# A change to a kernel

A Trainium2 kernel in raw Bass. Each change is traced through the code before it is run; then its result is given, and at the end why.

## The inputs

From the reference program:

~~~python
D_MODEL = 2048
BATCH = 1
SEQ = 256
DEPTH = 2
CHUNK = 64
N_MIXERS = 2
N_LAYERS_A = (DEPTH + 1) // 2
N_LAYERS_B = DEPTH // 2
HEAD_DIM = 64
N_Q_HEADS = D_MODEL // HEAD_DIM
N_KV_HEADS = max(4, N_Q_HEADS // 8)
GQA_GROUP = N_Q_HEADS // N_KV_HEADS
WINDOW = 128
WIN_CHUNKS = WINDOW // CHUNK
QKV_WIDTH = (N_Q_HEADS + 2 * N_KV_HEADS) * HEAD_DIM
SGU_CHUNK = 128
SGU_WIDTH = D_MODEL
SGU_GROUPS = 16
SGU_GROUP_DIM = SGU_WIDTH // SGU_GROUPS
D_FF = -(-8 * D_MODEL // (3 * 256)) * 256
N_MOD = 6
EPS = 1e-6
NEG_INF = -1e30
kernel_name = "hybrid_swa_sink_gmlp_adaln_trunk"
_drawn_inputs = setup_inputs
def setup_inputs(seed: int = 0) -> dict:
    key = jax.random.key(seed)
    ks = jax.random.split(key, 20)
    f32 = jnp.float32
    D = D_MODEL
    T = SGU_CHUNK
    nrm = lambda k, shape, s: jax.random.normal(k, shape, f32) * s
    return {
        "x": nrm(ks[0], (BATCH, SEQ, D), 1.0),
        "c": nrm(ks[1], (BATCH, D), 1.0),
        "w_ada": nrm(ks[2], (DEPTH, D, N_MOD * D), 0.5 * D ** -0.5),
        "b_ada": nrm(ks[3], (DEPTH, N_MOD * D), 0.02),
        "attn_w_qkv": nrm(ks[4], (N_LAYERS_A, D, QKV_WIDTH), D ** -0.5),
        "attn_q_gain": 1.0 + nrm(ks[5], (N_LAYERS_A, HEAD_DIM), 0.05),
        "attn_k_gain": 1.0 + nrm(ks[6], (N_LAYERS_A, HEAD_DIM), 0.05),
        "attn_sinks": nrm(ks[7], (N_LAYERS_A, N_Q_HEADS), 0.5),
        "attn_w_o": nrm(ks[8], (N_LAYERS_A, N_Q_HEADS * HEAD_DIM, D), (N_Q_HEADS * HEAD_DIM) ** -0.5),
        "sgu_w_in": nrm(ks[9], (N_LAYERS_B, D, 2 * SGU_WIDTH), D ** -0.5),
        "sgu_v_gain": 1.0 + nrm(ks[10], (N_LAYERS_B, SGU_WIDTH), 0.05),
        "sgu_w_s": nrm(ks[11], (N_LAYERS_B, SGU_GROUPS, T, T), T ** -0.5),
        "sgu_b_s": 1.0 + nrm(ks[12], (N_LAYERS_B, SGU_GROUPS, T), 0.05),
        "sgu_w_out": nrm(ks[13], (N_LAYERS_B, SGU_WIDTH, D), SGU_WIDTH ** -0.5),
        "ffn_w_gate": nrm(ks[14], (DEPTH, D, D_FF), D ** -0.5),
        "ffn_w_up": nrm(ks[15], (DEPTH, D, D_FF), D ** -0.5),
        "ffn_w_down": nrm(ks[16], (DEPTH, D_FF, D), D_FF ** -0.5),
    }
def setup_inputs(seed=0):
    import zlib
    import numpy as np
    out = dict(_drawn_inputs(seed))
    spreads = {}
    factors = {'attn_q_gain': 8.0,
     'attn_k_gain': 8.0,
     'attn_sinks': 8.0,
     'sgu_v_gain': 6.197,
     'sgu_b_s': 5.385}
    for name, (base, spread) in spreads.items():
        noise = np.random.default_rng([zlib.crc32(name.encode()), seed]).standard_normal(out[name].shape)
        drawn = base * np.exp(spread * noise) if base else spread * noise
        out[name] = __import__('jax').numpy.asarray(drawn.astype(out[name].dtype))
    for name, factor in factors.items():
        out[name] = (out[name] * factor).astype(out[name].dtype)
    return out
~~~

## The kernel

This version passes the check below. Parts that the changes do not touch are left out, as marked.

~~~python
from contextlib import ExitStack
import numpy as np
import concourse.bass as bass
from concourse import mybir
from concourse.alu_op_type import AluOpType as ALU
F32 = mybir.dt.float32
F32R = mybir.dt.float32r
ACT = mybir.ActivationFunctionType
AX = mybir.AxisListType
P = 128
D = 2048
S = 256
DT = D // P
FF = 5632
HEAD = 64
HEADS = D // HEAD
KV_HEADS = 4
PAIRS = HEADS // 2
NWIN = S // HEAD
GROUPS = 16
EPS = 1e-6
NMOD = 6
SH1, SC1, G1, SH2, SC2, G2 = range(NMOD)
RING = 8
KC = 2
NB = 512
BT = NB // P
SPLIT = 4
KI = DT // KC
AHEAD = 4
ADA_BLOCKS = NMOD * D // NB
ADA_PER_VECTOR = D // NB
MOD_COLS = NMOD * D // P
PHASES = [4, 4, 3]
QKV_BLOCKS = (HEADS + 2 * KV_HEADS) * HEAD // NB
OUT_BLOCKS = D // NB
def scores_after(j):
    group, t = divmod(j, PAIRS // KV_HEADS)
    return 8 * (group + 2) + 1 + 2 * t
# ... lines 40 to 46 stand in the diff
              [(QKV_BLOCKS + b, 2 * k + n) for b, k in OUT_ORDER for n in range(2)] +
              [(QKV_BLOCKS + b, k) for b in (2, 3) for k in range(KI)])
V_TURN_AT = {33 + 7 * k: k for k in range(4)}
MIX_AT = {35 + 7 * k: k for k in range(4)}
PARTED_BLOCKS = 5 * ADA_PER_VECTOR
PRO_ITEMS = 2 * ADA_PER_VECTOR * KI
# ... lines 53 to 59 stand in the diff
        per_unit += [rate] * (end - len(per_unit))
    total, done, out = sum(per_unit), 0.0, []
    for r in per_unit:
        out.append(int((done + r) * steps / total + 1e-6) - int(done * steps / total + 1e-6))
        done += r
    return out
ATTN_STEPS = weave_rates(ATTN_RATES, 3 * ADA_PER_VECTOR * DT)
BODY_STEPS = [0, 0, 1, 1, 2, 1, 1, 2, 1, 1, 2, 1, 1, 2, 0, 0]
BODY_SUM_AFTER = 11
def ada_parts(q):
    return 2 if q < PARTED_BLOCKS else 1
def ring_order(steps):
# ... lines 72 to 79 left out
class Stretch:
    def __init__(self, before, units, steps, block_units, repeat=1):
        self.units, self.steps, self.repeat, self.block_units = units, steps, repeat, block_units
        self.order = ring_order(steps)
        self.per_body = len(self.order)
        self.ada_items = sum(steps) // KC
        self.item0, self.unit0, self.block0, self.ada0 = before
        self.end = (self.item0 + self.per_body * repeat, self.unit0 + units * repeat,
                    self.block0 + units // block_units * repeat, self.ada0 + self.ada_items * repeat)
# ... lines 89 to 92 left out
    def sums_after(self):
        done, found = 0, {}
        for u, n in enumerate(self.steps):
            for _ in range(n):
                done += 1
                if done % DT == 0:
                    found[max(u - 2, 0)] = done // DT - 1
        return found
def plan():
    attn = Stretch((PRO_ITEMS, 0, 0, PRO_ITEMS), 72, ATTN_STEPS, 8)
    at = attn.end
    ffns = []
    for layer in range(2):
        if layer:
            sgu = Stretch(at, 96, weave(96, 128), 8)
            at = sgu.end
        phases = []
        for ph, blocks in enumerate(PHASES):
            woven = layer == 0 or ph == 0
            up = Stretch(at, 16, BODY_STEPS if woven else [0] * 16, 8, blocks)
            n = 8 * blocks
            down = Stretch(up.end, n, weave(n, ([32, 32, 16] if layer == 0 else [0] * 3)[ph], (2, 2, 8)[ph]), 2 * blocks)
            at = down.end
            phases.append((up, down))
        ffns.append(phases)
# ... lines 118 to 123 stand in the diff
NORM_BLOCKS = [0, 4, 7, 14]
V_BLOCKS = 10
HT = 2
HP = DT // HT
def trunk(nc, x_in, c_in, w_ada, b_ada, w_qkv, q_gain, k_gain, sinks, w_o, w_in, v_gain, w_s, b_s, w_out,
          w_gate, w_up, w_down, const_tiles, const_slopes, out):
    ctx = ExitStack()
    with ctx:
        def sb(name, shape, dt=F32):
            return ctx.enter_context(nc.sbuf_tensor(name, shape, dt))
        def sem(name):
            return ctx.enter_context(nc.semaphore(name))
# ... lines 136 to 146 left out
        slopes = sb("slopes", [P, PAIRS])
        sinkt = sb("sinkt", [P, PAIRS])
        mod = sb("mod", [P, 2 * MOD_COLS])
        bias_t = sb("bias_t", [P, 2 * MOD_COLS])
# ... lines 151 to 154 left out
        epst = sb("epst", [P, 1])
# ... lines 156 to 158 left out
        qrstd, qroot, smax, den, inv = (small[:, a:b] for a, b in ((0, 16), (16, 32), (32, 36), (36, 40), (40, 44)))
# ... lines 160 to 180 left out
        qbd = area(0, PAIRS // KV_HEADS, NWIN, P)
        kdup = area(2048, KV_HEADS, S)
# ... lines 183 to 186 left out
        qsq = area(7168, BT, S)
        vpad = area(8192, 2, S + HEAD)
        kraw = area(8832, 2, S)
        ksq = area(9344, 2, S)
        abias = [area(9856 + P * i, P) for i in range(2)]
        krstd = area(10112, 512)
        vbuf = area(0, DT, S)
        bs_b = [area(4096, 4, P), area(10240, 4, P)]
        ugate, yf = xr
        ws_raw = [area(8704, 4, P), area(9216, 4, P)]
        ws_t = area(9728, 4, P)
        acc = ctx.enter_context(nc.psum_tensor("acc", [P, 2, BT, S], F32))
        aux = ctx.enter_context(nc.psum_tensor("aux", [P, 4, 512], F32))
        ADA_COLS = aux[:, 3, 0:2 * MOD_COLS]
# ... lines 201 to 207 stand in the diff
        loaded = [sem(f"loaded{s}") for s in range(RING)]
        kdup_loaded = sem("kdup_loaded")
        ws_loaded = [sem("ws_loaded0"), sem("ws_loaded1")]
        out_stored = [sem("out_stored0"), sem("out_stored1")]
        hi_made = sem("hi_made")
        lo_made = sem("lo_made")
        units_done = sem("units_done")
        ada_steps = sem("ada_steps")
        ada_summed = sem("ada_summed")
        mod_made = sem("mod_made")
        acc_read = [sem("acc_read0"), sem("acc_read1")]
        eps_made = sem("eps_made")
# ... lines 220 to 232 left out
        parts_made = sem("parts_made")
        stat_summed = sem("stat_summed")
        root_made = sem("root_made")
        rstd_made = sem("rstd_made")
        xr_made = sem("xr_made")
        hf_made = sem("hf_made")
        h_hi_made = sem("h_hi_made")
        h_made = sem("h_made")
        att_cleared = sem("att_cleared")
        k_summed = sem("k_summed")
        k_root = sem("k_root")
        k_recip = sem("k_recip")
# ... lines 245 to 250 stand in the diff
        abias_made = sem("abias_made")
        scored = sem("scored")
        biased = sem("biased")
        max_made = sem("max_made")
        negmax_made = sem("negmax_made")
        exp_made = sem("exp_made")
        den_made = sem("den_made")
        inv_made = sem("inv_made")
        probs_made = sem("probs_made")
        p_turned = sem("p_turned")
        p_copied = sem("p_copied")
# ... lines 262 to 275 left out
        def mod_col(layer, m, tile):
            return layer * MOD_COLS + m * DT + tile
# ... lines 278 to 284 left out
        def _(sp):
# ... lines 286 to 293 left out
            def send(slot, source, kind, number):
                if held[slot] is not None and held[slot][0] == "w":
                    sp.wait_ge(lo_made, held[slot][1] + 1)
                elif held[slot] is not None:
# ... lines 298 to 300 left out
            def send_body(st, unit_source, i=0):
                q0 = st.ada0 // KI
                for r, (kind, n) in enumerate(st.order):
                    slot = st.place(r)[0]
                    if kind == "w":
                        send(slot, unit_source(n, i), "w", st.unit0 + st.units * i + n)
                    else:
                        layer, b = divmod(q0 + n // KI, ADA_BLOCKS)
                        send(slot, columns(ada_v[layer][n % KI], b + i), "a", st.ada0 + st.ada_items * i + n)
            sp.wait_ge(rows_loaded, 16)
            for n in range(PRO_ITEMS):
                send(n % RING, columns(ada_v[0][n % KI], n // KI), "a", n)
# ... lines 313 to 317 left out
            def sgu_unit(n, i):
                b, k = divmod(n, KI)
# ... lines 320 to 322 left out
            def send_ffn(layer):
                for ph, (up, down) in enumerate(FFN[layer]):
                    def up_unit(n, i):
                        return columns((gate_v, up_v)[n // KI][layer][n % KI], PHASES[0] * ph + i)
# ... lines 327 to 331 left out
                    body_of = {"w": up.units, "a": up.ada_items}
# ... lines 333 to 337 left out
            send_body(ATTN, attn_unit)
# ... lines 339 to 348 left out
        def _(pool):
            nc.gpsimd.memset(epst[:], EPS).then_inc(eps_made, 1)
            pool.wait_ge(h_made, HP)
            nc.gpsimd.memset(qbd, 0.0)
            nc.gpsimd.memset(vpad[:, :, 0:HEAD], 0.0)
            for i in range(2):
                nc.gpsimd.memset(sc[i][:, 0, 0:HEAD], -1e30)
                last = nc.gpsimd.memset(pr[i][:, 0, 0:HEAD], 0.0)
            last.then_inc(att_cleared, 1)
# ... lines 358 to 368 left out
        def _(act):
# ... lines 370 to 373 left out
            for l in range(2):
                act.dma_start(rows[0:MOD_COLS, 2 + l, :], b_ada[l].rearrange("(t p) -> t p", p=P))\
# ... lines 376 to 378 left out
            for half in range(2):
                for i, g in enumerate((q_gain, k_gain)):
                    act.dma_start(gains[HEAD * half:HEAD * half + HEAD, i:i + 1], g.rearrange("a d -> d a"))\
# ... lines 382 to 384 left out
            def square_block(n, source):
# ... lines 386 to 390 left out
                nc.scalar.activation(sq, source, ACT.Square).then_inc(squared, 1)
            def square_x(sub, b):
                square_block(NORM_BLOCKS[sub] + b, x[:, 4 * b:4 * b + 4, :])
            for b in range(4):
                act.wait_ge(x_turned, b + 1)
                nc.scalar.copy(x[:, 4 * b:4 * b + 4, :], acc[:, b % 2]).then_inc(x_copied, 1)
            act.wait_ge(rows_turned, 2)
            nc.scalar.copy(vgain[:], TURNED[:, DT:2 * DT])
            nc.scalar.copy(bias_t[:], TURNED[:, 2 * DT:2 * DT + 2 * MOD_COLS])
            nc.scalar.copy(sinkt[:], TURNED[:, 240:240 + PAIRS]).then_inc(vecs_copied, 1)
# ... lines 401 to 403 left out
            def square_tiles(sub, block):
                act.wait_ge(parts_made, NORM_BLOCKS[sub] + 3)
                for t in range(BT):
                    if t < BT - 1:
                        act.wait_ge(x_updated, (BT - 1) * (sub - 1) + t + 1)
                    else:
                        act.wait_ge(acc_read[block % 2], block // 2 + 1)
                    nc.scalar.activation(sq[:, t, :], x[:, DT - BT + t, :], ACT.Square).then_inc(tile_squared, 1)
            def norm_root(sub):
                act.wait_ge(stat_summed, sub + 1)
                act.wait_ge(eps_made, 1)
                nc.scalar.activation(root[:], aux[:, 2, 0:S], ACT.Sqrt, bias=epst[:], scale=1.0 / D)\
                    .then_inc(root_made, 1)
            def modulate(sub, k):
                layer, n = sub // 2, HP * sub + k
                scale, shift = (mod_col(layer, m, HT * k) for m in ((SC1, SC2)[sub % 2], (SH1, SH2)[sub % 2]))
                act.wait_ge(xr_made, n + 1)
                act.wait_ge(mod_made, vector_made(layer, (SC1, SC2)[sub % 2]))
                if k >= 4:
                    act.wait_ge(h_made, n - 3)
                for t in range(HT):
                    last = nc.scalar.activation(hf_piece[k % 4][:, t, :], xr_piece[k % 4][:, t, :], ACT.Identity,
                                                bias=mod[:, shift + t:shift + t + 1],
                                                scale=mod[:, scale + t:scale + t + 1])
                last.then_inc(hf_made, 1)
                act.wait_ge(hf_made, n + 1)
                nc.scalar.copy(h_hi[:, HT * k:HT * k + HT, :], hf_piece[k % 4]).then_inc(h_hi_made, 1)
# ... lines 431 to 435 left out
            def split_hi(st, u, i=0):
                slot, round_ = st.places("w", i)[u]
                unit = st.unit0 + st.units * i + u
                act.wait_ge(loaded[slot], 16 * round_)
                if st.unit0 + u >= SPLIT:
                    act.wait_ge(units_done, unit + 1 - SPLIT)
                nc.scalar.copy(w_hi[u % SPLIT][:], ring[slot][:]).then_inc(hi_made, 1)
            def split_stretch(st, after_last, after_unit, i=0, norm=None, later=lambda u: None):
                for u in range(st.units):
                    if u == (AHEAD - 1 if st.unit0 else 1):
                        after_last()
                    if u >= AHEAD:
                        after_unit(u - AHEAD)
                    split_hi(st, u, i)
                    if norm is not None and 2 <= u - 1 < HP:
                        modulate(norm, u - 1)
                    if u >= AHEAD:
                        later(u - AHEAD)
            norm_root(0)
            def read_kv():
                act.wait_ge(units_done, 8)
                act.wait_ge(att_cleared, 1)
                nc.scalar.copy(kraw, acc[:, 0, 0:2, :])
                nc.scalar.activation(ksq, acc[:, 0, 0:2, :], ACT.Square)
                nc.scalar.copy(vpad[:, :, HEAD:], acc[:, 0, 2:4, :]).then_inc(acc_read[0], 1)
            def read_q(g):
                b = 1 + g
                act.wait_ge(units_done, 8 * (b + 1))
# ... lines 464 to 474 stand in the diff
                nc.scalar.activation(abias[j % 2], dist, ACT.Copy, scale=slopes[:, j:j + 1]).then_inc(abias_made, 1)
            def exps(j):
                act.wait_ge(negmax_made, j + 1)
                if j >= 2:
                    act.wait_ge(p_turned, j - 1)
                for n in range(NWIN):
                    k0 = HEAD if n == 0 else 0
                    nc.scalar.activation(pr[j % 2][:, n, k0:], sc[j % 2][:, n, k0:], ACT.Exp,
                                         bias=negmax[j % 2][:, n:n + 1], accum_out=expsum[j % 2][:, n:n + 1])
                nc.scalar.activation(sinkexp[j % 2], negmax[j % 2], ACT.Exp, bias=sinkt[:, j:j + 1])\
                    .then_inc(exp_made, 1)
            def copy_turned(j):
# ... lines 487 to 489 left out
                nc.scalar.copy(pt[j % 2], aux[:, 1, :].rearrange("p (n q) -> p n q", n=NWIN)).then_inc(p_copied, 1)
            def o_hi(j):
                act.wait_ge(o_summed, j + 1)
                nc.scalar.copy(a_hi[:, j, :], aux[:, 2, S * (j % 2):S * (j % 2) + S]).then_inc(a_hi_made, 1)
            def after_out(b, block, sub):
                act.wait_ge(acc_read[block % 2], block // 2 + 1)
                square_x(sub, b)
            def attn_after(u):
# ... lines 498 to 502 left out
                if b == 1 and s == 1:
                    act.wait_ge(k_summed, 1)
                    nc.scalar.activation(krstd, aux[:, 0, :], ACT.Sqrt, bias=epst[:], scale=1.0 / HEAD)\
                        .then_inc(k_root, 1)
                if b == 1 and s in (2, 3):
                    act.wait_ge(v_turned, s - 1)
                    nc.scalar.copy(vtok[:, 2 * (s - 2):2 * (s - 2) + 2, :],
                                   aux[:, 1, :].rearrange("p (n d) -> p n d", n=2)).then_inc(v_copied, 1)
                if u == 10:
                    act.wait_ge(k_normed, 1)
                    kd = kdup.rearrange("p (m two) s -> p two m s", two=2)
                    for half in range(2):
                        for to in range(2):
                            act.dma_start(kd[HEAD * to:HEAD * to + HEAD, half], kraw[HEAD * half:HEAD * half + HEAD])\
                                .then_inc(kdup_loaded, 16)
                if u in TURN_AT:
# ... lines 519 to 530 stand in the diff
                    if j + 1 < PAIRS:
                        bias_of(j + 1)
            def out_after(u):
                if u in OUT_DONE:
                    after_out(OUT_DONE[u], QKV_BLOCKS + OUT_DONE[u], 1)
            split_stretch(ATTN, lambda: start_norm(0), out_after, norm=0, later=attn_after)
            def ffn(layer, start):
                sub, a0 = 2 * layer + 1, A_COUNT[layer]
                after_last = start
                for ph, (up, down) in enumerate(FFN[layer]):
                    gp, upp = up.block0 % 2, (up.block0 + 1) % 2
                    def after_up(i):
                        act.wait_ge(acc_read[upp], (up.block0 + 1) // 2 + 1 + i)
                        nc.scalar.copy(a_hi[:, bass.ds(4 * i, 4), :], hid).then_inc(a_hi_made, 1)
                    def after_gate(i):
                        act.wait_ge(units_done, up.unit0 + up.units * i + 8)
                        act.wait_ge(acc_read[upp], (up.block0 + 1) // 2 + i)
                        nc.scalar.activation(gate, acc[:, gp], ACT.Silu).then_inc(acc_read[gp], 1)
# ... lines 549 to 564 left out
            def store_block(b):
# ... lines 566 to 568 left out
                nc.scalar.copy(x_out[b % 2], aux[:, 0:2, :]).then_inc(out_copied, 1)
# ... lines 570 to 574 left out
            ffn(0, next_norm(1, ATTN.end[2] - 1))
            def sgu_after(u):
# ... lines 577 to 579 left out
                if s == 7 and b < 4:
                    act.wait_ge(units_done, SGU.unit0 + u + 1)
                    nc.scalar.activation(vbuf[:, 4 * b:4 * b + 4, :], acc[:, par], ACT.Gelu).then_inc(acc_read[par], 1)
                    act.wait_ge(acc_read[par], block // 2 + 1)
                    square_block(V_BLOCKS + b, vbuf[:, 4 * b:4 * b + 4, :])
                elif s == 7 and b < 8:
# ... lines 586 to 588 left out
                    nc.scalar.activation(ugate, acc[:, par], ACT.Gelu).then_inc(acc_read[par], 1)
                    act.wait_ge(y_made, b - 3)
                    nc.scalar.copy(a_hi[:, 4 * (b - 4):4 * (b - 4) + 4, :], yf).then_inc(a_hi_made, 1)
                elif s == 7:
                    after_out(b - 8, block, 3)
                if u == 32:
                    act.wait_ge(vstat_summed, 1)
                    nc.scalar.activation(vroot, VSTAT, ACT.Sqrt, bias=epst[:], scale=1.0 / D).then_inc(vroot_made, 1)
                if u in V_TURN_AT:
# ... lines 598 to 600 left out
                    for n in range(2):
                        last = nc.scalar.activation(v_tokens(k)[:, n, :], aux[:, n, :], ACT.Copy,
                                                    scale=vrstd[:, n:n + 1])
                    last.then_inc(vt_copied, 1)
            split_stretch(SGU, next_norm(2, FFN0[2][1].end[2] - 1), sgu_after, norm=2)
            ffn(1, next_norm(3, SGU.end[2] - 1))
            for b in range(OUT_BLOCKS):
                if OUT_TURNS[b] >= FFN1[2][1].units - AHEAD:
                    store_block(b)
        @block.vector
        def _(dve):
# ... lines 612 to 619 left out
            def ada_step(q, s, slot, round_, looped, after_loop, i=0):
                parts_n = ada_parts(q)
                into = ada[:, 0 if looped else q % 2, s % parts_n, :]
                if s % KC == 0:
                    dve.wait_ge(loaded[slot], 16 * round_)
                weight, scale = ring[slot][:, s % KC, :], c_act[:, s:s + 1]
                if s < parts_n:
                    if looped or after_loop or q >= 2:
                        dve.wait_ge(ada_summed, q + i - (0 if looped or after_loop else 1))
                    nc.vector.tensor_scalar(into, weight, scale, None, ALU.mult).then_inc(ada_steps, 1)
                else:
                    dve.wait_ge(ada_steps, DT * (q + i) + s - parts_n + 1)
                    nc.vector.scalar_tensor_tensor(out=into, in0=weight, scalar=scale, in1=into,
                                                   op0=ALU.mult, op1=ALU.add).then_inc(ada_steps, 1)
            def make_mod(q, i=0):
                cols = bass.ds(BT * q + BT * i, BT)
                dve.wait_ge(ada_summed, q + i + 1)
                nc.vector.tensor_tensor(mod[:, cols], ADA_COLS[:, cols], bias_t[:, cols], ALU.add)\
                    .then_inc(mod_made, 1)
            def update_x(layer, m, b, block, end_unit, by_tile=False):
                g = mod_col(layer, m, 4 * b)
                dve.wait_ge(units_done, end_unit)
                dve.wait_ge(mod_made, vector_made(layer, m))
                for t in range(BT):
                    xt = x[:, 4 * b + t, :]
                    last = nc.vector.scalar_tensor_tensor(out=xt, in0=acc[:, block % 2, t, :],
                                                          scalar=mod[:, g + t:g + t + 1], in1=xt,
                                                          op0=ALU.mult, op1=ALU.add)
                    if by_tile and t < BT - 1:
                        last.then_inc(x_updated, 1)
                last.then_inc(acc_read[block % 2], 1)
            def norm_x(sub, k):
                n = HP * sub + k
                if k == 0:
                    dve.wait_ge(root_made, sub + 1)
                    nc.vector.reciprocal(rstd[:], root[:]).then_inc(rstd_made, 1)
# ... lines 656 to 672 left out
            def start_first():
                make_mod(PRO_ITEMS // KI - 1)
                start_norm(0)
            def split_lo(st, u, i=0):
                slot = st.places("w")[u][0]
                dve.wait_ge(hi_made, st.unit0 + st.units * i + u + 1)
                nc.vector.tensor_tensor(w_lo[u % SPLIT][:], ring[slot][:], w_hi[u % SPLIT][:].bitcast(F32),
                                        ALU.subtract).then_inc(lo_made, 1)
            def split_stretch(st, after_last, after_unit, i=0, looped=False, after_loop=False,
                              norm=None, later=lambda u: None):
                step, sums = 0, st.sums_after()
                if looped:
                    sums = {BODY_SUM_AFTER: 0} if st.ada_items else {}
                for u in range(st.units):
                    if u == (AHEAD - 1 if st.unit0 else 1):
                        after_last()
                    if u >= AHEAD:
                        after_unit(u - AHEAD)
                    split_lo(st, u, i)
                    if norm is not None and 2 <= u - 1 < HP:
                        if u < HP:
                            norm_x(norm, u)
                        h_lo_of(norm, u - 1)
                    if u >= AHEAD:
                        later(u - AHEAD)
                    if u - AHEAD in sums:
                        make_mod(st.ada0 // KI + sums[u - AHEAD], i)
                    for _ in range(st.steps[u]):
                        q, s = divmod(step, DT)
                        ada_step(st.ada0 // KI + q, s, *st.places("a", i)[step // KC], looped,
                                 after_loop and q == 0, i)
                        step += 1
            for q in range(PRO_ITEMS // KI):
                for s in range(DT):
                    if q == 0 and s == 0:
                        dve.wait_ge(c_made, 1)
                    n = KI * q + s // KC
                    ada_step(q, s, n % RING, n // RING + 1, False, False)
                    if q == 7 and s == DT // 2:
                        for k in range(3):
                            norm_x(0, k)
                if q == 1:
# ... lines 715 to 718 left out
                if q:
                    make_mod(q - 1)
                if 3 <= q < 7:
                    reduce_x(0, q - 3)
            def norm_k():
                dve.wait_ge(vecs_loaded, 16 * 9)
                nc.vector.scalar_tensor_tensor(out=kgain[:], in0=gains[:, 0:1], scalar=HEAD ** -0.5,
                                               in1=gains[:, 1:2], op0=ALU.mult, op1=ALU.mult).then_inc(kgain_made, 1)
                dve.wait_ge(k_root, 1)
                nc.vector.reciprocal(krstd, krstd).then_inc(k_recip, 1)
# ... lines 729 to 733 left out
            def softmax_in(j):
                t, n_pairs = j % 4, PAIRS // KV_HEADS
                dve.wait_ge(scored, j + 1)
                dve.wait_ge(abias_made, j + 1)
                if j >= 2:
                    dve.wait_ge(exp_made, j - 1)
                for n in range(NWIN):
                    k0 = HEAD if n == 0 else 0
                    last = nc.vector.scalar_tensor_tensor(
                        out=sc[j % 2][:, n, k0:], in0=aux[:, 0, P * n + k0:P * n + P],
                        scalar=qrstd[:, n_pairs * t + n:n_pairs * t + n + 1], in1=abias[j % 2][:, k0:],
                        op0=ALU.mult, op1=ALU.add)
                last.then_inc(biased, 1)
                dve.wait_ge(biased, j + 1)
                nc.vector.tensor_reduce(out=smax, in_=sc[j % 2], axis=AX.X, op=ALU.max).then_inc(max_made, 1)
                dve.wait_ge(max_made, j + 1)
                nc.vector.tensor_scalar(negmax[j % 2], smax, sinkt[:, j:j + 1], -1.0, ALU.max, ALU.mult)\
                    .then_inc(negmax_made, 1)
            def softmax_out(j):
# ... lines 753 to 755 left out
                nc.vector.reciprocal(inv, den).then_inc(inv_made, 1)
# ... lines 757 to 759 left out
            def o_lo(j):
                dve.wait_ge(a_hi_made, j + 1)
                nc.vector.tensor_tensor(a_lo[:, j, :], aux[:, 2, S * (j % 2):S * (j % 2) + S],
                                        a_hi[:, j, :].bitcast(F32), ALU.subtract).then_inc(a_made, 1)
            def after_out(layer, m, b, block, end_unit, sub):
                last_block = b == OUT_BLOCKS - 1
                update_x(layer, m, b, block, end_unit, last_block)
                if not last_block:
                    reduce_x(sub, b)
            def attn_after(u):
                b, s = divmod(u, 8)
                if b == 1 and s == 1:
# ... lines 772 to 784 stand in the diff
                if u in OUT_DONE:
                    after_out(0, G1, OUT_DONE[u], QKV_BLOCKS + OUT_DONE[u], u + 1, 1)
            split_stretch(ATTN, start_first, out_after, norm=0, later=attn_after)
            def ffn(layer, start):
                sub, a0 = 2 * layer + 1, A_COUNT[layer]
                after_last = start
                done = 0
                for ph, (up, down) in enumerate(FFN[layer]):
                    gp, upp = up.block0 % 2, (up.block0 + 1) % 2
                    def multiply_up(i):
                        dve.wait_ge(units_done, up.unit0 + up.units * (i + 1))
                        dve.wait_ge(acc_read[gp], up.block0 // 2 + 1 + i)
                        nc.vector.tensor_tensor(hid, acc[:, upp], gate, ALU.mult).then_inc(acc_read[upp], 1)
# ... lines 798 to 802 left out
                    def body(i, after_last, norm, previous=None):
                        def after_unit(u):
                            if u == 0 and previous is not None:
                                hidden_lo(previous)
                        split_stretch(up, after_last, after_unit, i, looped=True, norm=sub if norm else None)
# ... lines 808 to 826 left out
            def next_norm(sub, last):
                def f():
                    last()
                    start_norm(sub)
                return f
            last = ffn(0, next_norm(1, lambda: after_out(
                0, G1, 3, ATTN.end[2] - 1, ATTN.units, 1)))
            def sgu_after(u):
# ... lines 835 to 838 left out
                elif s == 7 and b < 8:
                    dve.wait_ge(acc_read[block % 2], block // 2 + 1)
# ... lines 841 to 849 left out
                if u == 32:
                    dve.wait_ge(vroot_made, 1)
                    nc.vector.reciprocal(vrstd, vroot).then_inc(vrstd_made, 1)
                if u in V_TURN_AT:
# ... lines 854 to 857 left out
                    nc.vector.tensor_tensor(ws_t, aux[:, 2, :].rearrange("p (g t) -> p g t", g=4),
                                            rows_over(mask, 4), ALU.mult).then_inc(ws_masked, 1)
                if u in MIX_AT:
# ... lines 861 to 863 left out
                    for t in range(4):
                        last = nc.vector.scalar_tensor_tensor(
# ... lines 866 to 869 left out
                    last.then_inc(sv_made, 1)
            split_stretch(SGU, next_norm(2, last),
                          sgu_after, after_loop=True, norm=2)
            last = ffn(1, next_norm(3, lambda: after_out(
                1, G1, 3, SGU.end[2] - 1, SGU.end[1], 3)))
            last()
        @block.tensor
        def _(pe):
            def unit(st, u, act_hi, act_lo, kt, first, last_, par, i=0):
                pe.wait_ge(lo_made, st.unit0 + st.units * i + u + 1)
                hi, lo = w_hi[u % SPLIT], w_lo[u % SPLIT]
                for k in range(KC):
                    for t in range(BT):
                        cols, sums = slice(P * t, P * t + P), acc[:, par, t, :]
                        start = first and k == 0 and t % 2 == 0
                        stop = last_ and k == KC - 1
                        nc.tensor.matmul(sums, hi[:, k, cols], act_hi[:, kt + k, :], start=start, stop=False,
                                         skip_group_check=True)
                        nc.tensor.matmul(sums, hi[:, k, cols], act_lo[:, kt + k, :], start=False, stop=False,
                                         skip_group_check=True)
                        done = nc.tensor.matmul(sums, lo[:, k, cols], act_hi[:, kt + k, :], start=False, stop=stop,
                                                skip_group_check=True)
                done.then_inc(units_done, 1)
            def wait_sums_free(block, i=0):
                if block < 2:
# ... lines 895 to 905 stand in the diff
                                                sums[:, part, P * t:P * t + P], ones[:, 0:1],
                                                start=part == 0, stop=part == parts_n - 1, skip_group_check=True)
                done.then_inc(ada_summed, 1)
            def norm_stat(sub):
                by_tile = sub > 0
                blocks = 3 if by_tile else 4
                pe.wait_ge(parts_made, NORM_BLOCKS[sub] + blocks)
                for b in range(blocks):
                    done = nc.tensor.matmul(aux[:, 2, 0:S], ones, parts[:, b, :], start=b == 0, stop=b == 3)
                if by_tile:
                    for t in range(BT):
                        pe.wait_ge(tile_squared, BT * (sub - 1) + t + 1)
                        done = nc.tensor.matmul(aux[:, 2, 0:S], ones, sq[:, t, :], start=False, stop=t == BT - 1)
                done.then_inc(stat_summed, 1)
            def stay_warm(block, count):
                wait_sums_free(block)
                for n in range(count):
                    nc.tensor.matmul(acc[:, block % 2, 0, 0:P], ones, ones, start=True, stop=True,
# ... lines 924 to 928 left out
            for b in range(4):
                if b >= 2:
                    pe.wait_ge(x_copied, b - 1)
                for n in range(2):
                    for t in range(4):
                        done = nc.tensor.transpose(acc[:, b % 2, t, P * n:P * n + P],
# ... lines 935 to 939 left out
            for l in range(2):
                nc.tensor.transpose(TURNED[:, 2 * DT + MOD_COLS * l:2 * DT + MOD_COLS * (l + 1)],
                                    rows[0:MOD_COLS, 2 + l, :], ident[0:MOD_COLS, 0:MOD_COLS])
            for half in range(2):
                done = nc.tensor.matmul(TURNED[HEAD * half:HEAD * half + HEAD, 240:240 + PAIRS], ones[0:1, 0:HEAD],
                                        sink_row[0:1, half:HEADS:2], start=True, stop=True)
            done.then_inc(rows_turned, 1)
            for q in range(PRO_ITEMS // KI):
                if q == PRO_ITEMS // KI - 1:
                    norm_stat(0)
                ada_sum(q, False)
            def turn_v(r):
                if r:
                    pe.wait_ge(v_copied, r)
                for n in range(2):
                    for m in range(2):
                        key0 = HEAD * (2 * r + n)
# ... lines 957 to 969 stand in the diff
                            done = nc.tensor.matmul(QSTAT[HEAD * half:HEAD * half + HEAD, NWIN * t + n:NWIN * t + n + 1],
                                                    qsq[:, t, HEAD * n:HEAD * n + HEAD],
                                                    head_ones[:, HEAD * half:HEAD * half + 1], start=True, stop=True,
                                                    skip_group_check=True)
                done.then_inc(q_summed, 1)
# ... lines 975 to 980 stand in the diff
                    k0 = HEAD if n == 0 else 0
                    done = nc.tensor.matmul(aux[:, 0, P * n + k0:P * n + P], qbd[:, t, n, :],
                                            kdup[:, g, HEAD * (n - 1) + k0:HEAD * (n + 1)], start=True, stop=True,
                                            skip_group_check=True)
                done.then_inc(scored, 1)
            def turn_p(j):
# ... lines 987 to 993 stand in the diff
            def values(j):
                g = j // 4
                pe.wait_ge(p_copied, j + 1)
                if j:
                    pe.wait_ge(a_made, j)
                for n in range(NWIN):
                    for half in range(2):
                        col = S * (j % 2) + HEAD * n
                        done = nc.tensor.matmul(aux[HEAD * half:HEAD * half + HEAD, 2, col:col + HEAD],
                                                vtok[:, n, HEAD * g:HEAD * g + HEAD],
                                                pt[j % 2][:, n, HEAD * half:HEAD * half + HEAD], start=True, stop=True,
                                                skip_group_check=True)
                done.then_inc(o_summed, 1)
            def attn_after(u):
                b, s = divmod(u, 8)
                if b == 1 and s == 1:
                    pe.wait_ge(acc_read[0], 1)
                    nc.tensor.matmul(aux[:, 0, :], head_ones, ksq.rearrange("p m s -> p (m s)"), start=True,
                                     stop=True).then_inc(k_summed, 1)
                if b == 1 and s in (2, 3):
# ... lines 1014 to 1022 stand in the diff
            def run(st, activations, after_unit, i=0, looped=False, order=None):
                sums = st.sums_after() if not looped else {}
                for u in range(st.units):
                    b, v = divmod(u, st.block_units)
                    if order:
                        b, v = order[u]
                    block = st.block0 + b
                    if v == 0:
                        wait_sums_free(block, i)
                    hi, lo, wait_group = activations(b)
                    if wait_group is not None:
# ... lines 1034 to 1040 stand in the diff
            def use_h(sub, first):
                wait = (lambda v: pe.wait_ge(h_made, HP * sub + v + 1)) if first else None
                return h_hi, h_lo, wait
            def use_a(count, per_group, first):
                wait = (lambda v: pe.wait_ge(a_made, count + per_group * (v // 2 + 1))) if first else None
                return a_hi, a_lo, wait
            stay_warm(0, 12)
            run(ATTN, lambda b: use_h(0, b == 0) if b < QKV_BLOCKS else use_a(0, 4, b == QKV_BLOCKS), attn_after,
                order=ATTN_UNITS)
            def ffn(layer):
                sub, a0 = 2 * layer + 1, A_COUNT[layer]
                norm_stat(sub)
                stay_warm(FFN[layer][0][0].block0, 24)
                for ph, (up, down) in enumerate(FFN[layer]):
                    run(up, lambda b: use_h(sub, ph == 0 and b == 0), lambda u: None, looped=True)
                    with pe.Fori(1, up.repeat) as i:
                        run(up, lambda b: use_h(sub, False), lambda u: None, i, looped=True)
# ... lines 1058 to 1062 left out
            def turn_out(b):
                block = FFN1[2][1].block0 + b
                pe.wait_ge(acc_read[block % 2], block // 2 + 1)
                if b:
                    pe.wait_ge(out_copied, b)
                for n in range(2):
                    for t in range(4):
                        done = nc.tensor.transpose(aux[:, n, P * t:P * t + P], x[:, 4 * b + t, P * n:P * n + P], ident)
                done.then_inc(out_turned, 1)
            ffn(0)
            def sgu_after(u):
# ... lines 1074 to 1080 left out
                if u in V_TURN_AT:
# ... lines 1082 to 1087 left out
                    for t in range(4):
                        done = nc.tensor.transpose(aux[:, 2, P * t:P * t + P], ws_raw[k % 2][:, t, :], ident)
# ... lines 1090 to 1092 left out
                    for n in range(2):
                        for t in range(4):
                            done = nc.tensor.transpose(aux[:, n, P * t:P * t + P],
# ... lines 1096 to 1111 left out
            for b in range(OUT_BLOCKS):
                if OUT_TURNS[b] >= FFN1[2][1].units:
                    turn_out(b)
def constant_tiles():
    i = np.arange(P)
    half = i // HEAD
# ... lines 1118 to 1120 left out
    tiles[:, 2] = half[:, None] == half[None, :]
    tiles[:, 3] = np.abs(i[:, None] % HEAD + HEAD - i[None, :])
    tiles[:, 4] = half[None, :] >= half[:, None]
    return tiles
def constant_slopes():
    slope = -(2.0 ** (-8.0 * np.arange(1, HEADS + 1) / HEADS)).astype(np.float32)
    return np.ascontiguousarray(np.repeat(slope.reshape(PAIRS, 2).T, HEAD, axis=0))
# ... lines 1128 to 1141 left out
~~~

## The check

Each version is built for the chip and then run in the instruction-level simulator with its race detector on. The run must end, and the outputs must be finite and agree with the reference within bounds. A version can fail by a data race, a semaphore race, a deadlock, NaN or inf, wrong values, a read of memory that it has not written, or a refusal by the build. The simulator fills memory that was never written with NaN and refuses most reads of bytes that still belong to an earlier tile.

## Change 1, to the kernel above

~~~diff
--- before.py
+++ after.py
@@ -40,7 +40,8 @@
 SCORES_AT = {scores_after(j): j for j in range(PAIRS)}
 OUT_AT = {scores_after(j) + 1: j for j in range(PAIRS)}
 TURN_AT = {scores_after(j) + 3: j for j in range(PAIRS)}
-VALUES_AT = {scores_after(j) + 4: j for j in range(PAIRS)}
+VALUES_AT = {min(scores_after(j) + 5, 51): j for j in range(PAIRS)}
+STAT_AT = {scores_after(4 * g) - 1: g for g in range(KV_HEADS)}
 OUT_ORDER = [(0, 0), (0, 1), (0, 2), (1, 0), (1, 1), (1, 2), (0, 3), (1, 3)]
 OUT_DONE = {53: 0, 55: 1, 63: 2, 71: 3}
 ATTN_UNITS = ([(b, k) for b in range(QKV_BLOCKS) for k in range(KI)] +
@@ -53,7 +54,7 @@
 def weave(units, steps, free=2):
     done = [min(steps, steps * (u + 1) // (units - free)) for u in range(units)]
     return [b - a for a, b in zip([0] + done, done)]
-ATTN_RATES = [(4, 2), (21, 3.0), (56, 2.7), (70, 2.6), (72, 0)]
+ATTN_RATES = [(4, 2), (21, 3.2), (56, 2.4), (70, 2.9), (72, 0)]
 def weave_rates(rates, steps):
     per_unit = []
     for end, rate in rates:
@@ -118,6 +119,7 @@
     return attn, ffns[0], sgu, ffns[1]
 ATTN, FFN0, SGU, FFN1 = plan()
 FFN = [FFN0, FFN1]
+SUMS_BY = [PRO_ITEMS // KI + sum(at <= u for at in ATTN.sums_after()) for u in range(ATTN.units)]
 A_COUNT = [PAIRS, PAIRS + sum(PHASES) + 4]
 A_SGU = PAIRS + sum(PHASES)
 OUT_TURNS = [FFN1[2][1].block_units * (b + 1) + 2 for b in range(4)]
@@ -201,7 +203,7 @@
         TURNED = aux[:, 1, 0:256]
         MIXED = aux[:, 0:2, :].rearrange("p b (t s) -> p (b t) s", t=2)
         VSTAT = aux[:, 2, 0:2]
-        QSTAT = aux[:, 1, 0:16]
+        QSTAT = aux[:, 3, 2 * MOD_COLS:2 * MOD_COLS + 16]
         consts_loaded = sem("consts_loaded")
         rows_loaded = sem("rows_loaded")
         x_loaded = sem("x_loaded")
@@ -245,6 +247,7 @@
         k_normed = sem("k_normed")
         v_turned = sem("v_turned")
         v_copied = sem("v_copied")
+        q_squared = sem("q_squared")
         q_summed = sem("q_summed")
         q_root = sem("q_root")
         q_recip = sem("q_recip")
@@ -464,11 +467,13 @@
                 act.wait_ge(att_cleared, 1)
                 if g:
                     act.wait_ge(scored, 4 * g)
+                nc.scalar.activation(qsq, acc[:, b % 2], ACT.Square).then_inc(q_squared, 1)
                 for half in range(2):
                     hp = slice(HEAD * half, HEAD * half + HEAD)
-                    nc.scalar.copy(qbd[hp, :, :, HEAD * half:HEAD * half + HEAD].rearrange("p t n q -> p (t n) q"),
-                                   acc[hp, b % 2].rearrange("p t (n q) -> p (t n) q", q=HEAD))
-                nc.scalar.activation(qsq, acc[:, b % 2], ACT.Square).then_inc(acc_read[b % 2], 1)
+                    last = nc.scalar.copy(
+                        qbd[hp, :, :, HEAD * half:HEAD * half + HEAD].rearrange("p t n q -> p (t n) q"),
+                        acc[hp, b % 2].rearrange("p t (n q) -> p (t n) q", q=HEAD))
+                last.then_inc(acc_read[b % 2], 1)
             def bias_of(j):
                 if j >= 2:
                     act.wait_ge(biased, j - 1)
@@ -519,12 +524,12 @@
                     copy_turned(TURN_AT[u])
                 if u in VALUES_AT:
                     o_hi(VALUES_AT[u])
+                if u in STAT_AT:
+                    act.wait_ge(q_summed, STAT_AT[u] + 1)
+                    nc.scalar.activation(qroot, QSTAT, ACT.Sqrt, bias=epst[:], scale=1.0 / HEAD)\
+                        .then_inc(q_root, 1)
                 if u in SCORES_AT:
                     j = SCORES_AT[u]
-                    if j % 4 == 0:
-                        act.wait_ge(q_summed, j // 4 + 1)
-                        nc.scalar.activation(qroot, QSTAT, ACT.Sqrt, bias=epst[:], scale=1.0 / HEAD)\
-                            .then_inc(q_root, 1)
                     if j == 0:
                         bias_of(0)
                     exps(j)
@@ -772,13 +777,12 @@
                     norm_k()
                 if u in OUT_AT:
                     softmax_out(OUT_AT[u])
+                if u in STAT_AT:
+                    dve.wait_ge(q_root, STAT_AT[u] + 1)
+                    nc.vector.reciprocal(qrstd, qroot).then_inc(q_recip, 1)
                 if u in SCORES_AT:
-                    j = SCORES_AT[u]
-                    if j % 4 == 0:
-                        dve.wait_ge(q_root, j // 4 + 1)
-                        nc.vector.reciprocal(qrstd, qroot).then_inc(q_recip, 1)
-                        dve.wait_ge(q_recip, j // 4 + 1)
-                    softmax_in(j)
+                    dve.wait_ge(q_recip, SCORES_AT[u] // 4 + 1)
+                    softmax_in(SCORES_AT[u])
                 if u in VALUES_AT:
                     o_lo(VALUES_AT[u])
             def out_after(u):
@@ -895,11 +899,13 @@
                     pe.wait_ge(x_copied, 4)
                 else:
                     pe.wait_ge(acc_read[block % 2], block // 2 + i)
-            def ada_sum(q, looped, i=0):
+            def ada_sum(q, looped, i=0, stats=0):
                 sums, parts_n = ada[:, 0 if looped else q % 2], ada_parts(q)
                 pe.wait_ge(ada_steps, DT * (q + i + 1))
                 if looped or q:
                     pe.wait_ge(mod_made, q + i)
+                if stats:
+                    pe.wait_ge(q_root, stats)
                 for t in range(BT):
                     for part in range(parts_n):
                         done = nc.tensor.matmul(ADA_COLS[:, bass.ds(BT * q + BT * i + t, 1)],
@@ -957,13 +963,9 @@
                         done = nc.tensor.transpose(aux[:, 1, S * n + P * m:S * n + P * m + P],
                                                    vpad[:, m, key0:key0 + P], ident)
                 done.then_inc(v_turned, 1)
-            def q_stat(g):
-                b = 1 + g
-                pe.wait_ge(acc_read[b % 2], b // 2 + 1)
-                if g:
-                    pe.wait_ge(p_copied, 4 * g - 1)
-                else:
-                    pe.wait_ge(v_copied, 2)
+            def q_stat(g, u):
+                pe.wait_ge(q_squared, g + 1)
+                pe.wait_ge(mod_made, SUMS_BY[u])
                 for t in range(4):
                     for n in range(NWIN):
                         for half in range(2):
@@ -975,6 +977,8 @@
             def scores(j):
                 g, t = divmod(j, 4)
                 pe.wait_ge(kdup_loaded, 64)
+                if t == 0:
+                    pe.wait_ge(acc_read[(1 + g) % 2], (1 + g) // 2 + 1)
                 if j:
                     pe.wait_ge(biased, j)
                 for n in range(NWIN):
@@ -987,7 +991,6 @@
                 pe.wait_ge(probs_made, j + 1)
                 if j:
                     pe.wait_ge(p_copied, j)
-                pe.wait_ge(q_root, min((j + 1) // 4 + 1, KV_HEADS))
                 for n in range(NWIN):
                     done = nc.tensor.transpose(aux[:, 1, P * n:P * n + P], pr[j % 2][:, n, :], ident)
                 done.then_inc(p_turned, 1)
@@ -1014,9 +1017,9 @@
                     turn_v(s - 2)
                 if u in VALUES_AT:
                     values(VALUES_AT[u])
+                if u in STAT_AT:
+                    q_stat(STAT_AT[u], u)
                 if u in SCORES_AT:
-                    if SCORES_AT[u] % 4 == 0:
-                        q_stat(SCORES_AT[u] // 4)
                     scores(SCORES_AT[u])
                 if u in TURN_AT:
                     turn_p(TURN_AT[u])
@@ -1034,7 +1037,8 @@
                         wait_group(v)
                     unit(st, u, hi, lo, KC * v, v == 0, v == st.block_units - 1, block % 2, i)
                     if u in sums:
-                        ada_sum(st.ada0 // KI + sums[u], False)
+                        stats = sum(at < u for at in STAT_AT) if st is ATTN else 0
+                        ada_sum(st.ada0 // KI + sums[u], False, stats=stats)
                     if looped and st.ada_items and u == BODY_SUM_AFTER:
                         ada_sum(st.ada0 // KI, True, i)
                     after_unit(u)
~~~

### Trace

1. Hunks in order.
   - `VALUES_AT` moves from +4 to `min(+5, 51)`. `STAT_AT` is new.
   - `ATTN_RATES` changes, so the ada steps and sums move.
   - `SUMS_BY` is new, a table of `mod_made` counts.
   - `QSTAT` moves from `aux` bank 1 to bank 3, columns 192 to 207, beside `ADA_COLS`.
   - `q_squared` is a new semaphore.
   - `read_q` squares first, then copies to `qbd`, and `acc_read` rides on the last copy.
   - ACT and DVE: the root and the reciprocal move to `STAT_AT`.
   - PE: `ada_sum` gains a `q_root` wait, `q_stat` gets new waits, and `scores` gains an `acc_read` wait. `turn_p` loses its `q_root` wait. `q_stat` is issued at `STAT_AT`, and `run` passes `stats`.

2. Unit numbers. `scores_after(j)` is 8*(group+2)+1+2t = 17+2j: 17 for j=0, 39 for j=11, 47 for j=15. `TURN_AT` is 20+2j. `VALUES_AT` is now 22+2j: 22 for j=0, 36 for j=7, 44 for j=11, 50 for j=14, and 51 (capped from 52) for j=15. No key collides. `STAT_AT` is 16, 24, 32, 40.

3. Where do the ada sums fall? The rates total 8+54.4+84+40.6 = 187 for 192 steps. The cumulative count reaches multiples of 16 at u = 6, 11, 16, 20, 27, 33, 40, 46, 53, 59, 64, 69. `max(u - 2, 0)` gives keys 4, 9, 14, 18, 25, 31, 38, 44, 51, 57, 62, 67.

4. Can `q_stat` block on `make_mod`? On DVE, `later(u)` runs before `make_mod` of the same unit, and `later(16)` waits for `q_root`. A sum key of 16 would close a cycle, since `SUMS_BY[u]` counts `at <= u`. None of 16, 24, 32, 40 is among the keys. At u=16 the wait is `mod_made` >= 8+3 = 11, all made at key 14 or earlier. That is satisfiable.

5. Bank 3 sharing. `q_stat` waits until every issued ada sum has been read by `make_mod`. The next `ada_sum` (key 18) has stats=1 and waits `q_root` 1, so ACT's read of `QSTAT` is complete. DVE's next read of `ADA_COLS` follows that sum, so neither PE against a reader nor ACT against DVE meets in the bank. A `start=True` clears written-bits over the bank × quadrants, as the Trainium skill's PSUM page states, but the ada groups are complete by then, and cleared bits leave data alone.

6. `qsq` and `qbd`. `q_squared` is attached to the Square, and `q_stat(g)` waits for g+1. The next Square into `qsq` comes after ACT waited for `q_summed` g+1. `scores` with t=0 waits for `acc_read`, which now rides on the second copy: g=0 needs `acc_read[1]` >= 1, g=1 needs `acc_read[0]` >= 2. Both writes to `qbd` are covered; ScalarE's queue is strict FIFO.

7. `qroot` and `qrstd` reuse. ACT writes `qroot` for g=1 at unit 24, after `exps(3)` waited for `negmax_made` 4. DVE produced that after waiting for `q_recip` 1. The reader of the old `qroot` has finished.

8. `turn_p` loses a wait that protected `QSTAT` in bank 1. `QSTAT` is no longer there, and `v_copied` is outlasted by the chain `kdup`, scores, softmax. This place shows no fault of its own.

9. Delayed `values`: does anything consume its result at a fixed unit? In `run`, each trip does `wait_group(v)`, then `unit(...)`, then possibly `ada_sum`, then `after_unit(u)`. `values(VALUES_AT[u])` is thus issued on PE after unit u's own waits and matmuls. `ATTN_UNITS` has 5*8 = 40 QKV entries, then two per `OUT_ORDER` entry: units 40, 41 are (5, 0), (5, 1); 42, 43 are (5, 2), (5, 3); 44, 45 are (5, 4), (5, 5); 46 to 51 belong to block 6; 52, 53 are (5, 6), (5, 7).

10. For b == 5, `use_a(0, 4, True)` waits `a_made` >= `4 * (v // 2 + 1)`.
    - Unit 40 needs 4, which is `o_lo(3)`, fed by `values(3)` at 28. Met.
    - Unit 42 needs 8, fed by `values(7)` at 36. Met.
    - Unit 44 has v=4 and needs 12, fed by `values(11)`, whose place is now after unit 44.
    - Unit 52 needs 16, fed by `values(15)` at 51. The cap saves this one.

11. Does another path raise `a_made` to 12? In attention the increment is `o_lo(j)`, which waits `a_hi_made` j+1. `o_hi(j)` gives that after `o_summed` j+1, and the increment of `o_summed` ends `values(j)`. `values(j)` itself waits `a_made` j, and `A_COUNT` starts the next count at `PAIRS`, so one increment per pair is the scheme. After `values(10)` at unit 42, `a_made` can reach 11 only.

12. Following the stop: PE comes to unit 44 and waits `a_made` >= 12 with 11 in it. `values(11)` stands behind that wait on the same in-order stream. ACT's `o_hi(11)` waits for `o_summed` 12, and DVE's `o_lo(11)` waits for `a_hi_made` 12. Neither can proceed. With the old offset `values(11)` stood after unit 43, in front of the wait.

13. Weighing. The statistics move, bank 3 sharing and the `acc_read` handover close. The cycle at unit 44 holds on every schedule, and no earlier race or wrong read was found in the printed lines. The forecast is a hang: PE waiting for `a_made` 12 before the `values(11)` that would produce it.

Verdict before the run: it deadlocks (chance of passing: 3 in 100).

### Result

The version deadlocked.

~~~text
DeadlockException: Deadlock detected!
simulate(): machine quiescent with 12 timeline(s) still parked — deadlock:
  Core 0: DVE waits for ACT, ACT waits for PE, PE waits for DVE.
  The program has branches, so an instruction said to be still to come may never run.
  Core 0: DVE is stuck at I-6427 (TensorTensor, kernel.py:684): hi_made (Sem116) is 48 and must be >= 49. ACT I-3091 (TensorCopy, kernel.py:445) would add 1, but ACT is stuck at it; 487 more instructions would add to it.
  Core 0: ACT is stuck at I-3091 (TensorCopy, kernel.py:445): units_done (Sem118) is 44 and must be >= 45. PE I-11333 (Matmult, kernel.py:894) would add 1, but comes 24 instructions after I-11309, where PE is stuck; 491 more instructions would add to it.
  Core 0: PE is stuck at I-11309 (EventSemaphore, just before kernel.py:890): a_made (Sem171) is 11 and must be >= 12. DVE I-6435 (TensorTensor, kernel.
~~~

## Trying a fix

Steps 10 to 12 found it: PE's line shows `a_made` at 11 needing 12, the wait of unit 44 ahead of `values(11)`. The cut message's DVE and ACT stops follow. The repair must cap pair 11 at 43, as 51 caps pair 15; other pairs keep `+ 5`.

~~~diff
--- before.py
+++ after.py
@@ -41,5 +41,5 @@
 OUT_AT = {scores_after(j) + 1: j for j in range(PAIRS)}
 TURN_AT = {scores_after(j) + 3: j for j in range(PAIRS)}
-VALUES_AT = {min(scores_after(j) + 5, 51): j for j in range(PAIRS)}
+VALUES_AT = {min(scores_after(j) + 5, 43 if j < 12 else 51): j for j in range(PAIRS)}
 STAT_AT = {scores_after(4 * g) - 1: g for g in range(KV_HEADS)}
 OUT_ORDER = [(0, 0), (0, 1), (0, 2), (1, 0), (1, 1), (1, 2), (0, 3), (1, 3)]
~~~

`values(11)` now follows unit 43, so `o_lo(11)` can raise `a_made` to 12 before unit 44 needs it. Pairs 10 and 12 stay at 42 and 46, so no key collides, and `turn_p(11)` at 42 still precedes. At 43 PE issues `values(11)` before `scores(13)`, while ACT takes `o_hi(11)` before `exps(13)`: no new cycle. Unit 52 finds 16 through pair 15 at 51. The remaining risk is a later fault in left-out lines that the stop hid. Chance of passing: 90 in 100.

The patched version passed the check.

The pass confirms that `values(11)` ahead of unit 44 ends the hang, and that no later fault hidden by the stop fails the check; the patched version was not run on a chip. The patch cures the fault and gives up the one-unit delay of pair 11. Pairs 3, 7 and 15, at 28, 36 and 51, already precede units 40, 42 and 52, so no other place needs mending.

## Why change 1 failed

The deciding rule comes from the code: a wait must not stand ahead, in one engine's stream, of the instruction that feeds it. Before the change `VALUES_AT = {scores_after(j) + 4: j for j in range(PAIRS)}` kept `values(11)` in front of the wait. A chip would hang too: the Trainium skill's page on debugging hangs names unsatisfiable semaphore waits as a cause (not run on a chip).

The trace in hindsight. The forecast of a deadlock was right, by the real cause; steps 10 to 12 decided it. Step 12 names the waits of `o_hi(11)` and `o_lo(11)`; the message shows ACT and DVE parked earlier, at the splits of unit 48, which does not contradict it. Step 6 leans on left-out lines for the unit at which ACT calls `read_q`. The failing run compared no outputs and left the bank 3 sharing of step 5 unsettled beyond unit 43; the last `qbd` handover of step 6, before `scores(12)` at unit 41, lay ahead of the stop. The patched version keeps both and passes the check as a whole.

To carry over. When a change delays a producer by even one slot in a hand-woven engine stream, list for each consumer unit in that stream the count it waits for and check that every instruction of the stream on which that count depends, directly or through other engines, is issued before that unit, in the middle of the schedule as well as at a capped last entry.
